# Reordering of the Strassen entry phase of the up-projection across the PE, ACT, DVE and Pool streams

A Trainium2 kernel in raw Bass, reviewed for correctness before it was run.

## The reference

~~~python
import jax, jax.numpy as jnp
from jax import lax
import numpy as np
D_MODEL = 1024
BATCH = 1
SEQ = 512
DEPTH = 1
DEC_BATCH = 1
DEC_SEQ = 512
PAST_LEN = 128
MIX_WIDTH = D_MODEL
MLA_WIDTH = MIX_WIDTH // 2
POOL_WIDTH = MIX_WIDTH - MLA_WIDTH
N_HEADS = 8
QK_NOPE_DIM = 64
QK_ROPE_DIM = 32
QK_HEAD_DIM = QK_NOPE_DIM + QK_ROPE_DIM
V_HEAD_DIM = MLA_WIDTH // N_HEADS
Q_LORA_RANK = D_MODEL // 4
KV_LORA_RANK = D_MODEL // 8
ROPE_THETA = 10000.0
Q_BLOCK = 128
POOL_WINDOWS = (2, 4, 8, 16)
N_POOL_GROUPS = len(POOL_WINDOWS)
POOL_GROUP_DIM = POOL_WIDTH // N_POOL_GROUPS
IN_WIDTH = Q_LORA_RANK + KV_LORA_RANK + QK_ROPE_DIM + POOL_WIDTH
D_FF = 2816
CONV_WIDTH = 3
PLE_DIM = 256
EPS = 1e-6
kernel_name = 'hybrid_mla_pool_encoder'
def _rmsnorm(x, g):
    xf = x.astype(jnp.float32)
    y = xf * lax.rsqrt(jnp.mean(xf * xf, axis=-1, keepdims=True) + EPS)
    return (y * g.astype(jnp.float32)).astype(x.dtype)
def _rope_tables(seq_len, dim, dtype):
    inv = 1.0 / (ROPE_THETA ** (np.arange(0, dim, 2, dtype=np.float32) / dim))
    ang = np.arange(seq_len, dtype=np.float32)[:, None] * inv[None, :]
    emb = np.concatenate([ang, ang], axis=-1)
    return jnp.asarray(np.cos(emb), dtype), jnp.asarray(np.sin(emb), dtype)
def _rope(x, cos, sin):
    half = x.shape[-1] // 2
    rot = jnp.concatenate([-x[..., half:], x[..., :half]], axis=-1)
    return x * cos + rot * sin
def _attend(q_nope, q_rope, k_nope, k_rope, v):
    B, S, H, dn = q_nope.shape
    nb = S // Q_BLOCK
    scale = QK_HEAD_DIM ** -0.5
    def block(args):
        qn, qr = args
        s = jnp.einsum('bqhd,bkhd->bhqk', qn, k_nope) + jnp.einsum('bqhd,bkd->bhqk', qr, k_rope)
        pr = jax.nn.softmax(s.astype(jnp.float32) * scale, axis=-1).astype(v.dtype)
        return jnp.einsum('bhqk,bkhd->bqhd', pr, v)
    qn_b = q_nope.reshape(B, nb, Q_BLOCK, H, dn).transpose(1, 0, 2, 3, 4)
    qr_b = q_rope.reshape(B, nb, Q_BLOCK, H, QK_ROPE_DIM).transpose(1, 0, 2, 3, 4)
    out = lax.map(block, (qn_b, qr_b))
    return out.transpose(1, 0, 2, 3, 4).reshape(B, S, H * V_HEAD_DIM)
def _multiscale_pool(u, pool_w, pool_scale):
    B, S, C = u.shape
    uf = u.astype(jnp.float32)
    cs = jnp.concatenate([jnp.zeros((B, 1, C), jnp.float32), jnp.cumsum(uf, axis=1)], axis=1)
    t = np.arange(S)
    means = []
    for g, w in enumerate(POOL_WINDOWS):
        lo = np.clip(t - w // 2, 0, S)
        hi = np.clip(t - w // 2 + w, 0, S)
        c = cs[:, :, g * POOL_GROUP_DIM:(g + 1) * POOL_GROUP_DIM]
        cnt = jnp.asarray((hi - lo).astype(np.float32))[None, :, None]
        means.append((c[:, hi] - c[:, lo]) / cnt)
    pooled = jnp.stack(means, axis=2)
    diff = (pooled - uf.reshape(B, S, N_POOL_GROUPS, POOL_GROUP_DIM)).astype(u.dtype)
    mixed = jnp.einsum('bsgc,gcd->bsgd', diff, pool_w).reshape(B, S, C)
    return mixed * pool_scale
def _dwconv3(h, conv_w, conv_b):
    hp = jnp.pad(h, ((0, 0), (1, 1), (0, 0)))
    return hp[:, :-2] * conv_w[0] + h * conv_w[1] + hp[:, 2:] * conv_w[2] + conv_b
def _layer(x, p, norm1, w_in, q_a_norm, w_q_b, kv_a_norm, w_kv_b, pool_w, pool_scale, w_out,
           norm2, w_up, conv_w, conv_b, w_down, norm3, w_ple_gate, b_ple_gate, w_ple_proj):
    B, S, _ = x.shape
    h = _rmsnorm(x, norm1) @ w_in
    o1 = Q_LORA_RANK
    o2 = o1 + KV_LORA_RANK
    o3 = o2 + QK_ROPE_DIM
    c_q, c_kv, k_rope, u = h[..., :o1], h[..., o1:o2], h[..., o2:o3], h[..., o3:]
    q = jnp.einsum('bsr,rhd->bshd', _rmsnorm(c_q, q_a_norm), w_q_b)
    kv = jnp.einsum('bsr,rhd->bshd', _rmsnorm(c_kv, kv_a_norm), w_kv_b)
    q_nope, q_rope = q[..., :QK_NOPE_DIM], q[..., QK_NOPE_DIM:]
    k_nope, v = kv[..., :QK_NOPE_DIM], kv[..., QK_NOPE_DIM:]
    cos, sin = _rope_tables(S, QK_ROPE_DIM, x.dtype)
    q_rope = _rope(q_rope, cos[:, None, :], sin[:, None, :])
    k_rope = _rope(k_rope, cos, sin)
    attn = _attend(q_nope, q_rope, k_nope, k_rope, v)
    pool = _multiscale_pool(u, pool_w, pool_scale)
    x = x + jnp.concatenate([attn, pool], axis=-1) @ w_out
    up = _dwconv3(_rmsnorm(x, norm2) @ w_up, conv_w, conv_b)
    gate, val = up[..., :D_FF], up[..., D_FF:]
    x = x + (jax.nn.silu(gate) * val) @ w_down
    g = jax.nn.sigmoid(_rmsnorm(x, norm3) @ w_ple_gate + b_ple_gate)
    x = x + (p @ w_ple_proj) * g
    return x
def _trunk(x, p, norm1, w_in, q_a_norm, w_q_b, kv_a_norm, w_kv_b, pool_w, pool_scale, w_out,
           norm2, w_up, conv_w, conv_b, w_down, norm3, w_ple_gate, b_ple_gate, w_ple_proj, final_norm):
    for i in range(DEPTH):
        x = _layer(x, p[i], norm1[i], w_in[i], q_a_norm[i], w_q_b[i], kv_a_norm[i], w_kv_b[i],
                   pool_w[i], pool_scale[i], w_out[i], norm2[i], w_up[i], conv_w[i], conv_b[i],
                   w_down[i], norm3[i], w_ple_gate[i], b_ple_gate[i], w_ple_proj[i])
    return _rmsnorm(x, final_norm)
def setup_inputs(seed: int = 0) -> dict:
    key = jax.random.key(seed)
    ks = jax.random.split(key, 24)
    f32 = jnp.float32
    def nrm(k, shape, fan_in):
        return jax.random.normal(k, shape, f32) * (fan_in ** -0.5)
    def gain(k, shape):
        return 1.0 + 0.05 * jax.random.normal(k, shape, f32)
    L = DEPTH
    return {
        'x_prompt': jax.random.normal(ks[0], (BATCH, SEQ, D_MODEL), f32),
        'x_sample': jax.random.normal(ks[1], (DEC_BATCH, DEC_SEQ, D_MODEL), f32),
        'p_prompt': jax.random.normal(ks[2], (DEPTH, BATCH, SEQ, PLE_DIM), f32),
        'p_sample': jax.random.normal(ks[3], (DEPTH, DEC_BATCH, DEC_SEQ, PLE_DIM), f32),
        'norm1': gain(ks[4], (L, D_MODEL)),
        'w_in': nrm(ks[5], (L, D_MODEL, IN_WIDTH), D_MODEL),
        'q_a_norm': gain(ks[6], (L, Q_LORA_RANK)),
        'w_q_b': nrm(ks[7], (L, Q_LORA_RANK, N_HEADS, QK_HEAD_DIM), Q_LORA_RANK),
        'kv_a_norm': gain(ks[8], (L, KV_LORA_RANK)),
        'w_kv_b': nrm(ks[9], (L, KV_LORA_RANK, N_HEADS, QK_NOPE_DIM + V_HEAD_DIM), KV_LORA_RANK),
        'pool_w': nrm(ks[10], (L, N_POOL_GROUPS, POOL_GROUP_DIM, POOL_GROUP_DIM), POOL_GROUP_DIM),
        'pool_scale': gain(ks[11], (L, POOL_WIDTH)),
        'w_out': nrm(ks[12], (L, MIX_WIDTH, D_MODEL), MIX_WIDTH),
        'norm2': gain(ks[13], (L, D_MODEL)),
        'w_up': nrm(ks[14], (L, D_MODEL, 2 * D_FF), D_MODEL),
        'conv_w': nrm(ks[15], (L, CONV_WIDTH, 2 * D_FF), CONV_WIDTH),
        'conv_b': 0.02 * jax.random.normal(ks[16], (L, 2 * D_FF), f32),
        'w_down': nrm(ks[17], (L, D_FF, D_MODEL), D_FF),
        'norm3': gain(ks[18], (L, D_MODEL)),
        'w_ple_gate': nrm(ks[19], (L, D_MODEL, D_MODEL), D_MODEL),
        'b_ple_gate': 0.02 * jax.random.normal(ks[20], (L, D_MODEL), f32),
        'w_ple_proj': nrm(ks[21], (L, PLE_DIM, D_MODEL), PLE_DIM),
        'final_norm': gain(ks[22], (D_MODEL,)),
    }
def reference(x_prompt, x_sample, p_prompt, p_sample, norm1, w_in, q_a_norm, w_q_b, kv_a_norm, w_kv_b,
              pool_w, pool_scale, w_out, norm2, w_up, conv_w, conv_b, w_down, norm3, w_ple_gate,
              b_ple_gate, w_ple_proj, final_norm):
    y_prompt = _trunk(x_prompt, p_prompt, norm1, w_in, q_a_norm, w_q_b, kv_a_norm, w_kv_b, pool_w,
                      pool_scale, w_out, norm2, w_up, conv_w, conv_b, w_down, norm3, w_ple_gate,
                      b_ple_gate, w_ple_proj, final_norm)
    y_sample = _trunk(x_sample, p_sample, norm1, w_in, q_a_norm, w_q_b, kv_a_norm, w_kv_b, pool_w,
                      pool_scale, w_out, norm2, w_up, conv_w, conv_b, w_down, norm3, w_ple_gate,
                      b_ple_gate, w_ple_proj, final_norm)
    return (y_prompt, y_sample)
_drawn_inputs = setup_inputs
def setup_inputs(seed=0):
    import zlib
    import numpy as np
    out = dict(_drawn_inputs(seed))
    spreads = {}
    factors = {'q_a_norm': 8.0,
     'kv_a_norm': 8.0,
     'conv_b': 18.047,
     'norm3': 200.0,
     'b_ple_gate': 200.0,
     'pool_scale': 8.0,
     'norm2': 6.879,
     'p_prompt': 2.794,
     'p_sample': 2.796,
     'w_ple_gate': 3.976,
     'w_ple_proj': 2.785}
    for name, (base, spread) in spreads.items():
        noise = np.random.default_rng([zlib.crc32(name.encode()), seed]).standard_normal(out[name].shape)
        drawn = base * np.exp(spread * noise) if base else spread * noise
        out[name] = __import__('jax').numpy.asarray(drawn.astype(out[name].dtype))
    for name, factor in factors.items():
        out[name] = (out[name] * factor).astype(out[name].dtype)
    return out
~~~

## The kernel before

This version passed the check below.

Parts that the change does not touch are left out, as marked.

~~~python
from contextlib import ExitStack
import numpy as np
import concourse.bass as bass
from concourse import mybir
F32 = mybir.dt.float32
F32R = mybir.dt.float32r
ACT = mybir.ActivationFunctionType
ALU = mybir.AluOpType
AX_X = mybir.AxisListType.X
P = 128
D = 1024
S = 512
NSEQ = 2
KT = D // P
TT = S // P
Q_RANK, KV_RANK, ROPE, NOPE, V_DIM, HEADS = 256, 128, 32, 64, 64, 8
HEAD = NOPE + ROPE
POOL_WINDOWS = (2, 4, 8, 16)
PAD = 8
UB = S + 2 * PAD
FF = 2816
FT = FF // P
NPAIR = FT // 2
EPS = 1e-6
LINE = 16
N1 = 4 * 2 * FT
N2, N3, GQ = N1 + KT, N1 + 2 * KT, N1 + 3 * KT
GKV, PSC, BG = GQ + 2, GQ + 3, GQ + 7
NPAR = BG + KT
T_IN, T_POOL, T_ATT, T_OUT = 0, 6, 9, 17
POOL_TILE = {3: 2, 2: 3, 1: 4, 0: 7}
MIX_BANK = (6, 7, 4, 5, 6, 7, 6, 7)
T_UP = T_OUT + NSEQ * KT
T_DN = T_UP
NU = 7 * NPAIR
T_GATE = T_DN + NU
DN_G = (0, None, 2, None, None, 1, None)
DN_S = (None, 1, None, 2, 0, None, 3)
DN_W = ((0, 0), None, (1, 0), None, None, None, (1, 1))
DN_T = (None, 3, None, 1, 0, 2, None)
DN_FRESH = (0, 1, 4)
DN_ADD = ((1, 4), (1, 0), (0, 4), (0, 4), (0, 0), (1, 4))
# ... lines 43 to 46 left out
ACT_TURNED = (1, 3, 5, 7, 9)
ACT_SQUARES = 5
BANK = {"1": 0, "2": 0, "6": 1, "7": 1, "4": 1, "5": 2, "3": 2}
FRESH = ("1", "6", "5")
STEADY = ("1", "6", "5", "2", "7", "3", "4")
UP_SLOT = {"1": 0, "6": 1, "5": 2, "2": 3, "7": 0, "3": 1, "4": 2}
UP_COUNT = {"2": 1, "1": 2, "6": 3, "5": 4, "7": 5, "3": 6, "4": 7}
ENTRY = ("1", "5", "6", "2", "7", "3", "4")
PIECE = {"1": 0, "2": 4, "b": 8, "3": 12, "5": 16, "6": 20, "7": 24, "4": 28}
WHOLE_DONE = (1, 2, 4, 8)
def encoder(nc, x, p_in, w, y, consts):
    with ExitStack() as ctx:
        def sb(name, shape, dt=F32):
            return ctx.enter_context(nc.sbuf_tensor(name, shape, dt))
        def sem(name):
            return ctx.enter_context(nc.semaphore(name))
        par = sb("par", [P, LINE * -(-NPAR // LINE)])
        XT = sb("XT", [P, NSEQ * KT * S])
        XH = sb("XH", [P, NSEQ, KT, S], F32R)
        XL = sb("XL", [P, NSEQ, KT, S], F32R)
        XS = (1, 0)
        xt = XT[:, :].rearrange("p (s k t) -> p s k t", s=NSEQ, k=KT)
        R = sb("R", [P, NSEQ, S])
        ident = sb("ident", [P, P])
        ones = sb("ones", [P, P])
        WR = sb("WR", [P, 2, KT, P])
        WH = sb("WH", [P, 2, KT, P], F32R)
        WL = sb("WL", [P, 2, KT, P], F32R)
        diag = sb("diag", [P, TT, P])
        edge = sb("edge", [P, 4, 2 * PAD])
        V_COL, R_COL, SSX, NB, FS, FV, FR, HALF, CP = 0, 40, 80, 88, 100, 116, 124, 132, 140
        RS, RC = FS, FV
        col = sb("col", [P, LINE * -(-(CP + 32) // LINE)])
        SF = sb("SF", [P, LINE * -(-5124 // LINE)])
        with ExitStack() as tail:
            TL = tail.enter_context(nc.sbuf_tensor("TL", [P, 14 * D], F32))
        GHL = sb("GHL", [P, 2, 2, NSEQ, S], F32R)
        WDHL = sb("WDHL", [P, 2, 2, D], F32R)
        CHL = sb("CHL", [P, 2, 3, NSEQ, S], F32R)
        RB = sb("RB", [P, S])
        ones_r = sb("ones_r", [P, P], F32R)
        RH = sb("RH", [P, LINE], F32R)
        xtok = [v.rearrange("p (a d) -> p a d", a=TT) for v in (SF[:, 0:TT * D], TL[:, 0:TT * D])]
        prow = XT[:, 4096 - 512:4096].rearrange("p (a d) -> p a d", a=4)
        SQ = SF[:, 0:1024].rearrange("p (s t) -> p s t", s=NSEQ)
        SQT = SF[:, 1024:1536]
# ... lines 93 to 96 left out
        PD = XT[:, 0:4096].rearrange("p (s g t) -> p s g t", s=NSEQ, g=4)
        cs = XT[:, 4096:7168].rearrange("p (c s t) -> p c s t", c=3, s=NSEQ)
        PT = XT[:, :].rearrange("p (a k q) -> p a k q", a=4, k=TT)
        PB = [SF[:, 0:512], SF[:, 512:1024], SF[:, 4608:5120]]
        VB = [v.rearrange("p (k d) -> p k d", d=P) for v in (SF[:, 3072:4096], SF[:, 1536:2560])]
        QF = R
        QTMP = SQT
        DR = [SF[:, 2560:3072], diag[:, :, :].rearrange("p t q -> p (t q)")]
        QH, QL = GHL[:, 0], GHL[:, 1]
        KH = WDHL[:, 0].rearrange("p s (h t) -> p s h t", h=2)
        KL = WDHL[:, 1].rearrange("p s (h t) -> p s h t", h=2)
        AR = TL[:, 12 * D:14 * D].rearrange("p (a t) -> p a t", a=4)
        M1C = TL[:, 4 * D:6 * D].rearrange("p (a t) -> p a t", a=4)
        SB = XT[:, 0:4 * S].rearrange("p (a t) -> p a t", a=4)
        TB = XT[:, 4 * S:8 * S].rearrange("p (a t) -> p a t", a=4)
        SG = SF[:, 0:2048].rearrange("p (f s t) -> p f s t", f=2, s=NSEQ)
        CV = SF[:, 2048:3072].rearrange("p (s t) -> p s t", s=NSEQ)
        M5C = SF[:, 3072:4096].rearrange("p (f t) -> p f t", f=2)
        E1 = SF[:, 4096:5120].rearrange("p (f t) -> p f t", f=2)
        RAW = [WR, TL[:, 12 * D:14 * D].rearrange("p (a k m) -> p a k m", a=2, k=KT)]
        def quarter(f, r):
            return RAW[f][:, r // 2, 4 * (r % 2):4 * (r % 2) + 4, :]
        def s1_buf(f):
            return (RB[:, :], R[:, 1, :])[f].rearrange("p (k m) -> p k m", k=4)
        S2 = R[:, 0, :].rearrange("p (k m) -> p k m", k=4)
        def entry_at(kind):
            return 3 if kind == "1" else 8 + ENTRY.index(kind)
        def up_at(kind, f):
# ... lines 125 to 136 left out
        MOVE = {"1": (XH[:, 0, 0:4], XL[:, 0, 0:4]), "2": (XH[:, 0, 4:8], XL[:, 0, 4:8]),
# ... lines 138 to 140 left out
        RAWE = TL[:, 0:2 * D].rearrange("p (a k m) -> p a k m", a=2, k=KT)
        EWH, EWL = (WDHL[:, a].rearrange("p v (k m) -> p v k m", k=KT) for a in range(2))
        PTS = TL[:, 10 * D:12 * D].rearrange("p (a t) -> p a t", a=4)
        PTR = SF[:, 2048:4096].rearrange("p (a t) -> p a t", a=4)
        GH, GL = flat_g[:, 0], flat_g[:, 1]
        sq3 = [SF[:, 2052:2564], SF[:, 2564:3076]]
        ptok = TL[:, 8 * D:10 * D].rearrange("p (s t d) -> p s t d", s=NSEQ, t=TT)
        PLR = SF[:, 3076:3588].rearrange("p (a k m) -> p a k m", a=2, k=2)
        GZ = SF[:, 3588:4612].rearrange("p (a t) -> p a t", a=2)
        GS = [SF[:, 4612:5124], SF[:, 1540:2052]]
        PLH = WDHL[:, 0].rearrange("p k (a m) -> p a k m", m=P)
        PLL = WDHL[:, 1].rearrange("p k (a m) -> p a k m", m=P)
        PH, PL = (CHL[:, :, :, :, :].rearrange("p a c s t -> p (a c s t)")[:, b * D:(b + 2) * D].rearrange("p (k s t) -> p k s t", k=2, s=NSEQ)
                  for b in (0, 2))
        gain_row = TL[:, 0:D]
        OT = TL[:, D:4 * D].rearrange("p (a d) -> p a d", a=3)
        ps = [ctx.enter_context(nc.psum_tensor(f"ps{b}", [P, 512], F32)) for b in range(8)]
        xt_dram = nc.dram_tensor("xt_scratch", (P, NSEQ * KT * S), F32, kind="Internal").ap()
        pt_dram = nc.dram_tensor("pt_scratch", (P, 4 * S), F32, kind="Internal").ap()
        g_dram = nc.dram_tensor("g_scratch", (P, 3 * NPAIR * S), F32, kind="Internal").ap().rearrange("p (j c) -> p j c", j=3)
        s_dram = nc.dram_tensor("s_scratch", (P, NPAIR * 4 * S), F32, kind="Internal").ap()
        t_dram = nc.dram_tensor("t_scratch", (P, NPAIR * 4 * S), F32, kind="Internal").ap()
# ... lines 163 to 310 left out
        def _(sp):
# ... lines 312 to 362 left out
            def load_raw(i, f, r):
                cols = bass.ds(i * 2 * P + (f * P + (r // 2) * FF), P)
                sp.dma_start(quarter(f, r), w["w_up"][4 * P * (r % 2):4 * P * (r % 2 + 1), cols].rearrange("(k p) m -> p k m", p=P)).then_inc(raw_in[f][r % 2], 16)
            def load_first(r):
                sp.dma_start(RAWE[:, r // 2, 4 * (r % 2):4 * (r % 2) + 4, :], w["w_up"][4 * P * (r % 2):4 * P * (r % 2 + 1), (r // 2) * FF:(r // 2) * FF + P].rearrange(
                    "(k p) m -> p k m", p=P)).then_inc(raw_in[0][r % 2], 16)
            def store_x2(piece, s, a, b):
                cols = slice((XS[s] * KT + a) * S, (XS[s] * KT + b) * S)
# ... lines 371 to 423 left out
            for r, count in ((0, 10), (2, 12), (1, 13), (3, 14)):
                sp.wait_ge(uw_lo, count)
                load_raw(1, 1, r)
            sp.wait_ge(b_lo, 32)
            store_g(0, 0)
            for piece in range(4):
# ... lines 430 to 543 left out
        def _(pe):
# ... lines 545 to 838 left out
            def product(kind, f, k_slot, ks=range(4), fresh=False):
                hi, lo = MOVE[kind]
                wh, wl = up_w(WH, k_slot), up_w(WL, k_slot)
                for k in ks:
                    if fresh:
                        pe.wait_ge(b_lo, PIECE[kind] + k + 1)
                    ins = mm3(pe, ps[4 * f + BANK[kind]][:, :], wh[:, k, :], wl[:, k, :], hi[:, k, :], lo[:, k, :],
                              kind in FRESH and k == 0, k == 3, skip=True)
                if ks[-1] == 3:
                    ins.then_inc(m_done, 1)
            def whole(c, ks=range(KT)):
                s, val = divmod(c, 2)
                pe.wait_ge(uw_lo, 7 if val else 3)
                pe.wait_ge(x2_ready, KT + c + 5)
                for k in ks:
                    pe.wait_ge(b_lo, KT * s + k + 1)
                    hi, lo = (XH[:, s, k, :], XL[:, s, k, :]) if s == 0 or k >= 4 else (v[:, k, :] for v in MOVE["b"])
                    ins = mm3(pe, ps[c][:, :], EWH[:, val, k, :], EWL[:, val, k, :], hi, lo, k == 0, k == KT - 1)
                if ks[-1] == KT - 1:
                    ins.then_inc(m_done, 4 if c == 3 else 1)
            def entry(kind):
                idx = ENTRY.index(kind)
# ... lines 861 to 885 left out
            def down(n):
# ... lines 887 to 895 left out
                            pe.wait_ge(m_copied, 4 * NPAIR + m + 1)
                        else:
                            pe.wait_ge(dn_free, 4 * (p - 3) + m + 1)
                    ins = mm3(pe, ps[4 * (p % 2) + m][:, :], wh[:, m, :], wl[:, m, :], GH[:, n % 4, :], GL[:, n % 4, :],
                              k == 0 and p in DN_FRESH, k == NPAIR - 1, skip=True)
                    if k == NPAIR - 1:
                        ins.then_inc(dn_ready, 1)
                if k < NPAIR - 1:
                    ins.then_inc(dn_tile, 1)
            whole(0, range(0, 2))
            pe.wait_ge(sq_sum, 2 * KT - 1)
            pe.wait_ge(x_sq, ACT_SQUARES + 1)
            for t in range(TT):
                pe.matmul(ps[6][:, TT + t:TT + t + 1], SQ[:, 1, t * P:(t + 1) * P], ones[:, 0:1], start=True, stop=False)
                ins = pe.matmul(ps[6][:, TT + t:TT + t + 1], SQT[:, t * P:(t + 1) * P], ones[:, 0:1], start=False, stop=True)
            ins.then_inc(ss_ready, 1)
            whole(0, range(2, KT))
            spread(B_X2 + 1, 5)
            whole(1)
            entry("1")
            whole(2)
            whole(3)
            for kind in ENTRY[1:]:
                entry(kind)
            with pe.Fori(1, NPAIR) as i:
                up(i, 0)
                up(i, 1)
            for n in range(NU - 3):
                down(n)
            pe.wait_ge(sq_sum, 15 + 12)
            sums(6, 0).then_inc(ss_ready, 1)
            for n in range(NU - 3, NU):
                down(n)
            def gate(k):
# ... lines 930 to 936 left out
                for a in range(KT):
                    if m == 0:
                        pe.wait_ge(b_lo, 32 + X3_AT[s, a] + 1)
                    ins = mm3(pe, ps[4 + c][:, :], WH[:, slot(n), a, :], WL[:, slot(n), a, :],
                              XH[:, s, a, :], XL[:, s, a, :], a == 0, a == KT - 1)
# ... lines 942 to 985 left out
        def _(act):
# ... lines 987 to 1003 left out
            def squares(rows):
                for row in rows:
# ... lines 1006 to 1009 left out
                    act.activation(SF[:, 4096:5120], xtok[s][:, t, :], ACT.Square,
                                   accum_out=col[:, SSX + s * TT + t:SSX + s * TT + t + 1]).then_inc(x_sq, 1)
            act.wait_ge(consts_set, 1)
            act.activation(SF[:, 4096:4097], ones[:, 0:1], ACT.Copy)
# ... lines 1014 to 1103 left out
            def exponent(i, u):
# ... lines 1105 to 1107 left out
                act.activation(p_buf(i * 16 + u), s_bank(i * 16 + u)[:, :], ACT.Exp,
                               bias=col[:, NB + u % 4:NB + u % 4 + 1],
                               accum_out=col[:, RS + u:RS + u + 1]).then_inc(exp_done, 1)
            def turned(i, u):
                j, t = divmod(u, TT)
# ... lines 1113 to 1220 left out
            def ring_hi(n, more, free, count):
                act.wait_ge(ring_in[slot(n)], more * 8 + 16 * ((n - T_OUT) // 2 + 1))
                split_w_hi(act, n, free, count)
            def piece_hi(out, raw, free, count):
                act.wait_ge(free, count)
                act.activation(out, raw, ACT.Copy).then_inc(b_hi, 1)
            def up_hi(raw, free, count, slot_free, slot_count, k_slot):
                act.wait_ge(free, count)
                act.wait_ge(slot_free, slot_count)
# ... lines 1230 to 1236 left out
            for m in range(KT - 2):
                ring_hi(T_OUT + KT + m + 2, 0, wo_ready, KT + m + 1)
                if m < 2:
                    for r in range(2):
                        act.wait_ge(raw_in[0][r], 32)
                    act.activation(EWH[:, m], RAWE[:, m], ACT.Copy).then_inc(uw_hi, 3 + m)
                if m >= 2:
                    for k in range(2 * m - 4, 2 * m - 2):
                        piece_hi(XH[:, 0, k, :], xt[:, XS[0], k, :], t_ready, k + 1)
            up_hi(quarter(1, 0), raw_in[1][0], 32, wo_ready, 2 * KT - 1, 0)
            up_hi(s1_buf(1), ws_ready, 2, wo_ready, 2 * KT - 1, 1)
            up_hi(S2, ws_ready, 6, wo_ready, 2 * KT, 2)
            act.wait_ge(x2_ready, 2 * KT)
            act.wait_ge(sq_sum, 2 * KT - 1)
            act.activation(SQT, xt[:, XS[1], KT - 1, :], ACT.Square).then_inc(x_sq, 1)
            up_hi(quarter(1, 1), raw_in[1][1], 32, wo_ready, 2 * KT, 3)
            def copy_m1(i, f, steady=True):
                act.wait_ge(m_done, done_at("1", i, f, steady))
                if steady:
                    act.wait_ge(m_summed, i * 6 + (3 * f - 3))
                act.activation(E1[:, f, :], ps[4 * f][:, :], ACT.Copy).then_inc(m_copied, 1 if steady else 2)
            def copy_m5(i, f, steady=True):
                act.wait_ge(m_done, done_at("5", i, f, steady))
                if steady:
                    act.wait_ge(m_summed, i * 6 + (3 * f - 3))
                act.activation(M5C[:, f, :], ps[4 * f + 2][:, :], ACT.Copy).then_inc(m_copied, 1 if steady else 2)
            def taps_of(q, val, f):
                return col[:, CP + 2 * (2 * q + val) + f:CP + 2 * (2 * q + val) + f + 1]
            def centre(out, bank, val, f):
                act.activation(out, ps[4 * f + bank][:, :], ACT.Identity, scale=taps_of(1, val, f), bias=taps_of(3, val, f)).then_inc(tap1, 1)
            def gate0(i, f, steady=True, copied=False):
                act.wait_ge(cp_ready, i + 1)
                act.wait_ge(m_done, done_at("2", i, f, steady))
                if steady:
                    act.wait_ge(g_out[f], i * 16)
                    if copied:
                        act.wait_ge(s_sum, 1)
                    else:
# ... lines 1275 to 1280 left out
            def gate1(i, f, steady=True):
                act.wait_ge(m_done, done_at("3", i, f, steady))
                centre(SG[:, f, 1, :], 2, 0, f)
            def val0(i, f, steady=True):
                act.wait_ge(m_done, done_at("4", i, f, steady))
                act.wait_ge(g_ready, i * 4 + 2 * f)
                centre(CV[:, 0, :], 1, 1, f)
            def silu(i, f, s):
                act.wait_ge(conv_done, i * 8 + (4 * f + 2 * s + 1))
                act.activation(SG[:, f, s, :], SG[:, f, s, :], ACT.Silu).then_inc(silu_done, 1)
            def whole_centre(c):
                out = (SG[:, 0, 0, :], CV[:, 1, :], SG[:, 0, 1, :], CV[:, 0, :])[c]
                bank, val = (0, 3, 2, 1)[c], c % 2
                act.wait_ge(m_done, WHOLE_DONE[bank])
                centre(out, bank, val, 0)
            for k in range(KT):
                piece_hi((MOVE["b"][0][:, k, :] if k < 4 else XH[:, 1, k, :]), xt[:, XS[1], k, :], t_ready, KT + k + 1)
            for k in range(4):
                piece_hi(XH[:, 1, k, :], xt[:, XS[0], k, :], t_ready, 2 * KT + k + 1)
            copy_m1(0, 1, False)
            up_hi(quarter(1, 2), ws_ready, 4, m_done, entry_at("1"), 0)
            for k in range(4):
                piece_hi(MOVE["6"][0][:, k, :], xt[:, XS[0], k, :], t_ready, 2 * KT + 4 + k + 1)
            act.wait_ge(cp_ready, 1)
            whole_centre(0)
            copy_m5(0, 1, False)
            up_hi(s1_buf(0), ws_ready, 8, m_done, entry_at("5"), 1)
            for k in range(4):
                piece_hi(MOVE["7"][0][:, k, :], xt[:, XS[1], k, :], tp_ready, k + 1)
            up_hi(quarter(1, 3), raw_in[1][1], 32, m_done, entry_at("6"), 2)
            whole_centre(1)
            for k in range(4):
                piece_hi(MOVE["4"][0][:, k, :], xt[:, XS[0], 4 + k, :], t4_ready, k + 1)
            up_hi(quarter(0, 1), raw_in[0][1], 64, m_done, entry_at("2"), 3)
            up_hi(quarter(0, 0), raw_in[0][0], 64, m_done, entry_at("7"), 0)
            for c in range(2, 4):
                whole_centre(c)
            up_hi(S2, ws_ready, 10, m_done, entry_at("3"), 1)
            silu(0, 0, 0)
            silu(0, 0, 1)
            gate0(0, 1, False)
            up_hi(s1_buf(0), ws_ready, 9, m_done, entry_at("4"), 2)
            val1(0, 1, False)
            gate1(0, 1, False)
            silu(0, 1, 0)
            val0(0, 1, False)
            copy_m1(1, 0)
            silu(0, 1, 1)
            def up_block(i, f, more=True, copied=False):
                n, raws = i + f, 4 * (1 - f)
                if not copied:
                    copy_m1(i, f)
                up_hi(quarter(f, 2), ws_ready, i * 8 + (4 * f + 3), m_done, i * 14 + up_at("1", f), UP_SLOT["7"])
                up_hi(quarter(f, 1), ws_ready, i * 8 + (4 * f + 4), m_done, i * 14 + up_at("6", f), UP_SLOT["3"])
                copy_m5(i, f)
                up_hi(quarter(f, 3), raw_in[f][1], i * 32 + 32, m_done, i * 14 + up_at("5", f), UP_SLOT["4"])
                gate0(i, f, copied=copied)
                if more:
                    up_hi(quarter(1 - f, 1), raw_in[1 - f][1], n * 32 + 32, m_done, i * 14 + up_at("2", f), UP_SLOT["2"])
                    up_hi(quarter(1 - f, 0), raw_in[1 - f][0], n * 32 + 32, m_done, i * 14 + up_at("7", f), UP_SLOT["1"])
                val1(i, f)
                gate1(i, f)
                if more:
                    up_hi(S2, ws_ready, i * 8 + (4 * f + 6), m_done, i * 14 + up_at("3", f), UP_SLOT["6"])
                silu(i, f, 0)
                val0(i, f)
                if more:
                    up_hi(s1_buf(1 - f), ws_ready, i * 8 + (4 * f + 5), m_done, i * 14 + up_at("4", f), UP_SLOT["5"])
                silu(i, f, 1)
            up_block(1, 0, copied=True)
            up_block(1, 1)
            with act.Fori(2, NPAIR - 1) as i:
                up_block(i, 0)
# ... lines 1354 to 1356 left out
            def down_w(n):
                act.wait_ge(wd_in[n % 4], 16 * (n // 4 + 2))
                if n < 4:
                    act.wait_ge(m_done, last * 14 + up_at("2734"[n], 1))
                else:
                    act.wait_ge(*unit_done(n - 4))
                act.activation(up_w(WH, d_slot(n)), up_w(WR, d_slot(n)), ACT.Copy).then_inc(w_hi, 1)
            def down_g(n):
                act.wait_ge(g_in[n % 4], 16 * (n // 4 + 2))
                if n < 4:
                    act.wait_ge(m_done, last * 14 + up_at("6", 1))
                else:
                    act.wait_ge(*unit_done(n - 4))
                act.activation(GH[:, n % 4, :], AR[:, n % 4, :], ACT.Copy).then_inc(g_hi, 1)
            copy_m1(last, 1)
            up_hi(quarter(1, 2), ws_ready, last * 8 + 7, m_done, last * 14 + up_at("1", 1), UP_SLOT["7"])
            up_hi(quarter(1, 1), ws_ready, last * 8 + 8, m_done, last * 14 + up_at("6", 1), UP_SLOT["3"])
            copy_m5(last, 1)
            up_hi(quarter(1, 3), raw_in[1][1], last * 32 + 32, m_done, last * 14 + up_at("5", 1), UP_SLOT["4"])
# ... lines 1376 to 1441 left out
            def finish(tiles):
                for t in tiles:
                    for h in range(2):
# ... lines 1445 to 1448 left out
                        act.activation(SQ[:, h, :], f_bank(g)[:, :], ACT.Square,
                                       accum_out=col[:, FS + g:FS + g + 1]).then_inc(f_sq, 1)
            for k in range(2):
                ple_hi(k, m_summed, 6 * NPAIR + 4)
# ... lines 1453 to 1468 left out
        def _(dve):
            def f32(v):
                return v.bitcast(F32)
            dve.memset(ones[:, :], 1.0).then_inc(consts_set, 1)
            dve.memset(col[:, HALF:HALF + 8], -0.5).then_inc(consts_set, 1)
            dve.wait_ge(consts_set, 1)
            dve.tensor_copy(ones_r[:, :], ones[:, :])
# ... lines 1476 to 1521 left out
            for row in range(ACT_SQUARES, NSEQ * TT):
# ... lines 1523 to 1526 left out
                dve.tensor_tensor_reduce(R[:, :, :].rearrange("p s t -> p (s t)"), xtok[s][:, t, :], xtok[s][:, t, :], 1.0, 0.0,
                                         ALU.mult, ALU.add, col[:, SSX + row:SSX + row + 1]).then_inc(x_split, 1)
            dve.wait_ge(x_split, NSEQ * KT + NSEQ * TT - ACT_SQUARES)
            dve.wait_ge(x_sq, ACT_SQUARES)
# ... lines 1531 to 1663 left out
            def inverse(i, s):
                dve.wait_ge(exp_done, i * 16 + 8 * (s + 1))
                if i:
                    dve.wait_ge(dr_ready, i * 2 + s - 1)
                dve.reciprocal(col[:, RC + 8 * s:RC + 8 * s + 8], col[:, RS + 8 * s:RS + 8 * s + 8]).then_inc(rc_ready, 1)
            def scale_rows(i, s):
                dve.wait_ge(o_ready, i * 2 + s + 1)
# ... lines 1671 to 1767 left out
            def norm_x2(s, m):
# ... lines 1769 to 1771 left out
                dve.scalar_tensor_tensor(xt[:, XS[s], m, :], xt[:, XS[s], m, :], par[:, N2 + m:N2 + m + 1], ps[4 + s][:, :],
                                         ALU.mult, ALU.mult).then_inc(t_ready, 1)
            def piece_lo(kind, k, raw):
                dve.wait_ge(b_hi, PIECE[kind] + k + 1)
                hi, lo = MOVE[kind]
                dve.tensor_tensor(lo[:, k, :], raw, f32(hi[:, k, :]), ALU.subtract).then_inc(b_lo, 1)
            def up_lo(raw, k_slot, count):
                dve.wait_ge(uw_hi, count)
                dve.tensor_tensor(up_w(WL, k_slot), raw, f32(up_w(WH, k_slot)), ALU.subtract).then_inc(uw_lo, 1)
# ... lines 1781 to 1816 left out
            def sum_t1(k):
                dve.wait_ge(t_ready, KT + k + 1)
                dve.wait_ge(b_lo, PIECE["1"] + k + 1)
                dve.tensor_tensor(xt[:, XS[0], k, :], xt[:, XS[1], k, :], xt[:, XS[0], k, :], ALU.subtract).then_inc(t_ready, 1)
            def sum_t2(k):
                dve.wait_ge(t_ready, 2 * KT + k + 1)
                dve.wait_ge(b_lo, PIECE["5"] + k + 1)
                dve.tensor_tensor(xt[:, XS[0], k, :], xt[:, XS[1], 4 + k, :], xt[:, XS[0], k, :], ALU.subtract).then_inc(t_ready, 1)
            def sum_t3(k):
                dve.wait_ge(b_lo, PIECE["b"] + k + 1)
                dve.tensor_tensor(xt[:, XS[1], k, :], xt[:, XS[1], 4 + k, :], xt[:, XS[1], k, :], ALU.subtract).then_inc(tp_ready, 1)
            for m in range(KT):
                norm_x2(1, m)
# ... lines 1830 to 1843 left out
            def add_u2(i, f, steady=True):
                dve.wait_ge(m_done, done_at("6", i, f, steady))
                dve.wait_ge(m_copied, copy_at(0, i, f, steady))
                dve.tensor_tensor(ps[4 * f + 1][:, :], ps[4 * f + 1][:, :], E1[:, f, :], ALU.add).then_inc(m_summed, 1 if steady else 2)
            def add_v(i, f, steady=True):
                dve.wait_ge(m_copied, copy_at(1, i, f, steady))
                dve.wait_ge(m_summed, sum_at(0, i, f, steady))
                dve.tensor_tensor(ps[4 * f + 2][:, :], ps[4 * f + 1][:, :], M5C[:, f, :], ALU.add).then_inc(m_summed, 1 if steady else 2)
            def add_c22(i, f, steady=True):
                dve.wait_ge(m_done, done_at("7", i, f, steady))
                if steady:
                    dve.wait_ge(conv_done, i * 8 + (4 * f - 6))
                dve.tensor_tensor(ps[4 * f + 3][:, :], ps[4 * f + 1][:, :], M5C[:, f, :], ALU.add).then_inc(m_summed, 1 if steady else 2)
            def taps_of(q, val, f):
                return col[:, CP + 2 * (2 * q + val) + f:CP + 2 * (2 * q + val) + f + 1]
            def tap_left(i, f, c):
                val, bank = c % 2, (0, 3, 2, 1)[c]
                out = (SG[:, f, 0], CV[:, 1], SG[:, f, 1], CV[:, 0])[c]
                dve.wait_ge(tap1, i * 8 + (4 * f + c + 1))
                dve.scalar_tensor_tensor(out[:, 1:S], ps[4 * f + bank][:, 0:S - 1], taps_of(0, val, f), out[:, 1:S],
                                         ALU.mult, ALU.add).then_inc(tap0, 1)
            def tap_right(i, f, c):
                val, bank = c % 2, (0, 3, 2, 1)[c]
                out = (SG[:, f, 0], CV[:, 1], SG[:, f, 1], CV[:, 0])[c]
# ... lines 1868 to 1872 left out
                dve.wait_ge(conv_done, i * 8 + (4 * f + (4, 2)[s]))
                dve.tensor_tensor(SG[:, f, s, :], SG[:, f, s, :], CV[:, s, :], ALU.mult).then_inc(g_ready, 1)
            for k in range(4):
                sum_t3(k)
                if k < 2:
                    piece_lo("6", 2 + k, xt[:, XS[0], 2 + k, :])
                else:
                    if k == 2:
                        up_lo(quarter(1, 2), 0, 12)
                    piece_lo("7", k - 2, xt[:, XS[1], k - 2, :])
            add_u2(0, 1, False)
            piece_lo("7", 2, xt[:, XS[1], 2, :])
            add_v(0, 1, False)
            up_lo(s1_buf(0), 1, 13)
            piece_lo("7", 3, xt[:, XS[1], 3, :])
            for c in range(2):
                tap_left(0, 0, c)
                tap_right(0, 0, c)
            add_c22(0, 1, False)
            for k in range(2):
                piece_lo("4", k, xt[:, XS[0], 4 + k, :])
            up_lo(quarter(1, 3), 2, 14)
            for k in range(2, 4):
                piece_lo("4", k, xt[:, XS[0], 4 + k, :])
            up_lo(quarter(0, 1), 3, 15)
            up_lo(quarter(0, 0), 0, 16)
            for c in range(2, 4):
                tap_left(0, 0, c)
                tap_right(0, 0, c)
            up_lo(S2, 1, 17)
            product(0, 0, 1)
            product(0, 0, 0)
            tap_left(0, 1, 0)
            tap_right(0, 1, 0)
            up_lo(s1_buf(0), 2, 18)
            for c in range(1, 4):
                tap_left(0, 1, c)
                tap_right(0, 1, c)
            def up_block(i, f, more=True, behind=False):
                base = 7 * f
                up_lo(quarter(f, 2), UP_SLOT["7"], i * 14 + (base + 5))
                add_u2(i, f)
                if not behind:
                    up_lo(quarter(f, 1), UP_SLOT["3"], i * 14 + (base + 6))
                add_v(i, f)
                if behind:
                    up_lo(quarter(f, 1), UP_SLOT["3"], i * 14 + (base + 6))
                up_lo(quarter(f, 3), UP_SLOT["4"], i * 14 + (base + 7))
                if more:
                    up_lo(quarter(1 - f, 1), UP_SLOT["2"], i * 14 + (base + 8))
                add_c22(i, f)
                if behind:
                    product(0, 1, 1)
                    product(0, 1, 0)
                tap_left(i, f, 0)
                if more:
                    up_lo(quarter(1 - f, 0), UP_SLOT["1"], i * 14 + (base + 9))
                tap_right(i, f, 0)
                tap_left(i, f, 1)
                if more:
                    up_lo(S2, UP_SLOT["6"], i * 14 + (base + 10))
                tap_right(i, f, 1)
                tap_left(i, f, 2)
                if more:
                    up_lo(s1_buf(1 - f), UP_SLOT["5"], i * 14 + (base + 11))
                tap_right(i, f, 2)
                tap_left(i, f, 3)
                product(i, f, 1)
                tap_right(i, f, 3)
                product(i, f, 0)
            up_block(1, 0, behind=True)
            up_block(1, 1)
            with dve.Fori(2, NPAIR - 1) as i:
# ... lines 1946 to 1952 left out
            def down_gl(n):
                dve.wait_ge(g_hi, n + 1)
                dve.tensor_tensor(GL[:, n % 4, :], AR[:, n % 4, :], f32(GH[:, n % 4, :]), ALU.subtract).then_inc(g_lo, 1)
            up_lo(quarter(1, 2), UP_SLOT["7"], last * 14 + 12)
            add_u2(last, 1)
            up_lo(quarter(1, 1), UP_SLOT["3"], last * 14 + 13)
            add_v(last, 1)
            up_lo(quarter(1, 3), UP_SLOT["4"], last * 14 + 14)
# ... lines 1961 to 1996 left out
            def x3_low(j):
                s, m = X3[j]
                dve.wait_ge(b_hi, 32 + j + 1)
                dve.scalar_tensor_tensor(XL[:, s, m, :], xt[:, XS[s], m, :], par[:, N3 + m:N3 + m + 1], f32(XH[:, s, m, :]),
                                         ALU.mult, ALU.subtract).then_inc(b_lo, 1)
            def p_low(s):
                for k in range(2):
# ... lines 2004 to 2043 left out
            def finish(tiles):
                def stats(t):
                    dve.wait_ge(f_sq, 2 * t + 2)
                    dve.tensor_tensor(col[:, FV + t:FV + t + 1], col[:, FS + 2 * t:FS + 2 * t + 1],
                                      col[:, FS + 2 * t + 1:FS + 2 * t + 2], ALU.add).then_inc(f_sum, 1)
                    dve.wait_ge(f_sum, t + 1)
                    mean(col[:, FV + t:FV + t + 1], col[:, FV + t:FV + t + 1], D, f_v)
                stats(tiles[0])
                for t in tiles:
# ... lines 2053 to 2057 left out
                    for h in range(2):
                        cols = slice(h * S, (h + 1) * S)
                        dve.scalar_tensor_tensor(OT[:, t % 3, cols], f_bank(2 * t + h)[:, :],
                                                 col[:, FR + t:FR + t + 1], gain_row[:, cols], ALU.mult, ALU.mult).then_inc(f_out, 1)
            def norm3(s):
                dve.wait_ge(ss_ready, 6 + s)
# ... lines 2064 to 2089 left out
        def _(pool):
# ... lines 2091 to 2095 left out
            def root(q, n, count):
                pool.wait_ge(v_ready, count)
                pool.tensor_tensor(col[:, R_COL + 4 * q:R_COL + 4 * q + n], col[:, V_COL + 4 * q:V_COL + 4 * q + n],
                                   col[:, HALF:HALF + n], ALU.pow).then_inc(col_ready, 1)
            pool.wait_ge(win_in[0], 16)
            rot_columns(T_IN, KT)
# ... lines 2102 to 2197 left out
            def place_taps(i, first=False):
                if not first:
                    pool.wait_ge(conv_done, i * 8)
                pool.tensor_copy(col[:, CP:CP + 16].rearrange("p (k f) -> p k f", f=2),
                                 par[:, 0:N1].rearrange("p (k f) -> p k f", f=FT)[:, :, bass.ds(i * 2, 2)]).then_inc(cp_ready, 1)
            def combine(out, a, b, op, count, step=1):
                pool.tensor_tensor(out, a, b, op).then_inc(ws_ready, step)
                pool.wait_ge(ws_ready, count)
            with pool.Fori(0, KT) as m:
                squares(0, m, x2_ready, m + 1, m + 1)
            root(B_X2, 4, 5)
            place_taps(0, first=True)
            for r in range(2):
                pool.wait_ge(raw_in[1][r], 32)
            combine(s1_buf(1), quarter(1, 2), quarter(1, 3), ALU.add, 2, step=2)
            combine(quarter(1, 2), quarter(1, 0), quarter(1, 2), ALU.subtract, 4, step=2)
            combine(S2, s1_buf(1), quarter(1, 0), ALU.subtract, 6, step=2)
            combine(s1_buf(0), quarter(1, 1), S2, ALU.subtract, 8, step=2)
            with pool.Fori(0, KT - 1) as m:
                squares(1, m, x2_ready, m + (KT + 1), m + (KT + 1))
            root(B_X2 + 1, 4, 6)
            pool.wait_ge(b_lo, PIECE["7"] + 4)
            for k in range(4):
                pool.tensor_tensor(xt[:, XS[0], 4 + k, :], xt[:, XS[0], 4 + k, :], xt[:, XS[0], k, :], ALU.subtract).then_inc(t4_ready, 1)
            pool.wait_ge(uw_lo, 13)
            pool.wait_ge(b_lo, 32)
            def up_sums(i, f, paired=False):
                n, base, wide = i * 8, 4 * f, 7 * f
                for r in range(2):
                    pool.wait_ge(raw_in[f][r], i * 32 + 32)
                pool.wait_ge(uw_lo, i * 14 + (wide - 8))
                combine(s1_buf(f), quarter(f, 2), quarter(f, 3), ALU.add, n + (base + 1))
                pool.wait_ge(uw_lo, i * 14 + (wide - 4))
                combine(S2, s1_buf(f), quarter(f, 0), ALU.subtract, n + (base + 2))
                combine(quarter(f, 2), quarter(f, 0), quarter(f, 2), ALU.subtract, n + (base + 3))
                if paired:
                    s_pair_copied(i - 1)
                pool.wait_ge(uw_lo, i * 14 + (wide + 1))
                combine(quarter(f, 1), quarter(f, 1), S2, ALU.subtract, n + (base + 4))
            def sum_s(out, a, b, op, count):
                pool.tensor_tensor(out, a, b, op).then_inc(s_sum, 1)
# ... lines 2239 to 2310 left out
_WEIGHTS = ["norm1", "w_in", "q_a_norm", "w_q_b", "kv_a_norm", "w_kv_b", "pool_w", "pool_scale", "w_out", "norm2",
# ... lines 2312 to 2324 left out
def kernel(**inputs):
# ... lines 2326 to 2329 left out
    def dram(name, a):
        a = np.ascontiguousarray(a)
        arrays[f"in_{name}"] = a
        return nc.dram_tensor(f"in_{name}", a.shape, mybir.dt.from_np(a.dtype), kind="ExternalInput").ap()
# ... lines 2334 to 2337 left out
    y = [nc.dram_tensor(f"out_{i}", (S, D), F32, kind="ExternalOutput").ap() for i in range(NSEQ)]
# ... lines 2339 to 2342 left out
~~~

## The change

The change shortens the entry into the up-projection by filling stalls on each engine. PE interleaves three k-steps of the first plain product with the small square-sum matmuls, and ACT loads the Silu table early. ACT also prepares the "7" operand pieces sooner and mixes the next weight splits with the "4" pieces. DVE and the second tile's last taps, products and Silu are reordered to match, and one Pool wait is dropped so that the next weight sums start earlier.

~~~diff
--- before.py
+++ after.py
@@ -907,10 +907,12 @@
             pe.wait_ge(x_sq, ACT_SQUARES + 1)
             for t in range(TT):
                 pe.matmul(ps[6][:, TT + t:TT + t + 1], SQ[:, 1, t * P:(t + 1) * P], ones[:, 0:1], start=True, stop=False)
                 ins = pe.matmul(ps[6][:, TT + t:TT + t + 1], SQT[:, t * P:(t + 1) * P], ones[:, 0:1], start=False, stop=True)
+                if t < TT - 1:
+                    whole(0, [2 + t])
             ins.then_inc(ss_ready, 1)
-            whole(0, range(2, KT))
+            whole(0, range(5, KT))
             spread(B_X2 + 1, 5)
             whole(1)
             entry("1")
             whole(2)
@@ -1249,8 +1251,9 @@
             act.wait_ge(x2_ready, 2 * KT)
             act.wait_ge(sq_sum, 2 * KT - 1)
             act.activation(SQT, xt[:, XS[1], KT - 1, :], ACT.Square).then_inc(x_sq, 1)
             up_hi(quarter(1, 1), raw_in[1][1], 32, wo_ready, 2 * KT, 3)
+            act.activation(col[:, FR:FR + 1], ones[:, 0:1], ACT.Silu)
             def copy_m1(i, f, steady=True):
                 act.wait_ge(m_done, done_at("1", i, f, steady))
                 if steady:
                     act.wait_ge(m_summed, i * 6 + (3 * f - 3))
@@ -1302,31 +1305,33 @@
             for k in range(4):
                 piece_hi(MOVE["6"][0][:, k, :], xt[:, XS[0], k, :], t_ready, 2 * KT + 4 + k + 1)
             act.wait_ge(cp_ready, 1)
             whole_centre(0)
+            for k in range(3):
+                piece_hi(MOVE["7"][0][:, k, :], xt[:, XS[1], k, :], tp_ready, k + 1)
             copy_m5(0, 1, False)
             up_hi(s1_buf(0), ws_ready, 8, m_done, entry_at("5"), 1)
-            for k in range(4):
-                piece_hi(MOVE["7"][0][:, k, :], xt[:, XS[1], k, :], tp_ready, k + 1)
+            piece_hi(MOVE["7"][0][:, 3, :], xt[:, XS[1], 3, :], tp_ready, 4)
             up_hi(quarter(1, 3), raw_in[1][1], 32, m_done, entry_at("6"), 2)
             whole_centre(1)
             for k in range(4):
                 piece_hi(MOVE["4"][0][:, k, :], xt[:, XS[0], 4 + k, :], t4_ready, k + 1)
-            up_hi(quarter(0, 1), raw_in[0][1], 64, m_done, entry_at("2"), 3)
-            up_hi(quarter(0, 0), raw_in[0][0], 64, m_done, entry_at("7"), 0)
-            for c in range(2, 4):
-                whole_centre(c)
+                if k == 0:
+                    up_hi(quarter(0, 1), raw_in[0][1], 64, m_done, entry_at("2"), 3)
+                if k == 1:
+                    up_hi(quarter(0, 0), raw_in[0][0], 64, m_done, entry_at("7"), 0)
+            whole_centre(2)
             up_hi(S2, ws_ready, 10, m_done, entry_at("3"), 1)
+            whole_centre(3)
+            up_hi(s1_buf(0), ws_ready, 9, m_done, entry_at("4"), 2)
             silu(0, 0, 0)
             silu(0, 0, 1)
             gate0(0, 1, False)
-            up_hi(s1_buf(0), ws_ready, 9, m_done, entry_at("4"), 2)
             val1(0, 1, False)
             gate1(0, 1, False)
             silu(0, 1, 0)
             val0(0, 1, False)
             copy_m1(1, 0)
-            silu(0, 1, 1)
             def up_block(i, f, more=True, copied=False):
                 n, raws = i + f, 4 * (1 - f)
                 if not copied:
                     copy_m1(i, f)
@@ -1334,8 +1339,10 @@
                 up_hi(quarter(f, 1), ws_ready, i * 8 + (4 * f + 4), m_done, i * 14 + up_at("6", f), UP_SLOT["3"])
                 copy_m5(i, f)
                 up_hi(quarter(f, 3), raw_in[f][1], i * 32 + 32, m_done, i * 14 + up_at("5", f), UP_SLOT["4"])
                 gate0(i, f, copied=copied)
+                if copied:
+                    silu(0, 1, 1)
                 if more:
                     up_hi(quarter(1 - f, 1), raw_in[1 - f][1], n * 32 + 32, m_done, i * 14 + up_at("2", f), UP_SLOT["2"])
                     up_hi(quarter(1 - f, 0), raw_in[1 - f][0], n * 32 + 32, m_done, i * 14 + up_at("7", f), UP_SLOT["1"])
                 val1(i, f)
@@ -1884,29 +1891,28 @@
             piece_lo("7", 2, xt[:, XS[1], 2, :])
             add_v(0, 1, False)
             up_lo(s1_buf(0), 1, 13)
             piece_lo("7", 3, xt[:, XS[1], 3, :])
+            up_lo(quarter(1, 3), 2, 14)
             for c in range(2):
                 tap_left(0, 0, c)
                 tap_right(0, 0, c)
             add_c22(0, 1, False)
             for k in range(2):
                 piece_lo("4", k, xt[:, XS[0], 4 + k, :])
-            up_lo(quarter(1, 3), 2, 14)
-            for k in range(2, 4):
-                piece_lo("4", k, xt[:, XS[0], 4 + k, :])
             up_lo(quarter(0, 1), 3, 15)
+            piece_lo("4", 2, xt[:, XS[0], 6, :])
             up_lo(quarter(0, 0), 0, 16)
-            for c in range(2, 4):
-                tap_left(0, 0, c)
-                tap_right(0, 0, c)
+            piece_lo("4", 3, xt[:, XS[0], 7, :])
+            tap_left(0, 0, 2)
+            tap_right(0, 0, 2)
             up_lo(S2, 1, 17)
+            tap_left(0, 0, 3)
+            tap_right(0, 0, 3)
+            up_lo(s1_buf(0), 2, 18)
             product(0, 0, 1)
             product(0, 0, 0)
-            tap_left(0, 1, 0)
-            tap_right(0, 1, 0)
-            up_lo(s1_buf(0), 2, 18)
-            for c in range(1, 4):
+            for c in range(2):
                 tap_left(0, 1, c)
                 tap_right(0, 1, c)
             def up_block(i, f, more=True, behind=False):
                 base = 7 * f
@@ -1915,13 +1921,19 @@
                 if not behind:
                     up_lo(quarter(f, 1), UP_SLOT["3"], i * 14 + (base + 6))
                 add_v(i, f)
                 if behind:
+                    tap_left(0, 1, 2)
+                    tap_right(0, 1, 2)
                     up_lo(quarter(f, 1), UP_SLOT["3"], i * 14 + (base + 6))
+                    tap_left(0, 1, 3)
+                    tap_right(0, 1, 3)
+                    add_c22(i, f)
                 up_lo(quarter(f, 3), UP_SLOT["4"], i * 14 + (base + 7))
                 if more:
                     up_lo(quarter(1 - f, 1), UP_SLOT["2"], i * 14 + (base + 8))
-                add_c22(i, f)
+                if not behind:
+                    add_c22(i, f)
                 if behind:
                     product(0, 1, 1)
                     product(0, 1, 0)
                 tap_left(i, f, 0)
@@ -2219,9 +2231,8 @@
             pool.wait_ge(b_lo, PIECE["7"] + 4)
             for k in range(4):
                 pool.tensor_tensor(xt[:, XS[0], 4 + k, :], xt[:, XS[0], 4 + k, :], xt[:, XS[0], k, :], ALU.subtract).then_inc(t4_ready, 1)
             pool.wait_ge(uw_lo, 13)
-            pool.wait_ge(b_lo, 32)
             def up_sums(i, f, paired=False):
                 n, base, wide = i * 8, 4 * f, 7 * f
                 for r in range(2):
                     pool.wait_ge(raw_in[f][r], i * 32 + 32)
~~~

## The check

The check is the build for the chip, then a run in the instruction-level simulator with its race detector on. The run must end, and the outputs must be finite and agree with the reference within bounds. The ways it can end:

A. it passes
B. a data race: two accesses to the same memory (SBUF, PSUM or DRAM) that nothing orders, a PSUM bank conflict among them
C. a semaphore race: a wait that different increments can meet, or an increment or clear that is not ordered with a wait and can change what the wait sees
D. deadlock or hang: instructions wait on each other for ever, whether the build finds the cycle, the simulator stops, or the run times out
E. NaN or inf turns up in an output or on the way
F. wrong values: finite, but they differ from the reference by more than the check allows
G. a read of memory that was never written or still holds another tile's data, or an access out of bounds
H. the build refuses the kernel: no space, an operand or instruction that the hardware rules do not allow, or a check of the builder such as low-precision accumulation
I. the chip stops the program with an error

## The review, before the run

**PE.** `whole(0, [2 + t])` accumulates in `ps[0]`, while the small sums use columns of `ps[6]`. The Trainium skill's "PSUM — Partial Sum Buffer" says a starting matmul clears written-bits only in its own bank, so the two groups do not disturb each other. `ins` still names the last small matmul when `ss_ready` is incremented.

That increment now also needs `b_lo` 5. `x_sq` 6 comes after ACT has issued all eight "1"/"2" highs. A cycle would need DVE to wait on `ss_ready` before its fifth low piece. That DVE code is not shown, so a small risk remains.

**Silu preload.** `col[:, FR]` is column 124, which is also `RC + 8`. The softmax reciprocals were consumed before the first `wo_ready` increment, and ACT has already waited for `wo_ready` 2*KT. The final norm rewrites the column much later. Safe.

**Counts.** ACT still gives `uw_hi` 12 to 18 and `b_hi` 25 to 32 in the old order, and DVE consumes them in that order.
- PE reaches `m_done` 3 after entry "1", 4 and 8 after `whole(2)` and `whole(3)`, then 9 to 14.
- "4" needs `b_lo` 32, `uw_lo` 14 and `add_c22`. DVE reaches these with nothing beyond `m_done` 12. No cycle.
- S2 (`m_done` 13) and `s1_buf(0)` (`m_done` 14) come after that. No cycle.

**Late taps and Silu.** `tap_left(0, 1, 2)` and `tap_left(0, 1, 3)` need `tap1` 7 and 8, both issued before `copy_m1(1, 0)`. `silu(0, 1, 1)` needs `conv_done` 7, which follows `add_v(1, 0)`, and ACT has done `copy_m5(1, 0)` by then. `gate0(1, 0)` needs `cp_ready` 2, so `conv_done` 8. It also needs `s_sum` 1, which should require only tile 0's products. `val1(1, 0)` still follows the Silu that its predecessor's product needs.

**Dropped Pool wait.** `up_sums(1, 0)` writes `RB`, `R[:, 0]` and `WR`. These are covered by `uw_lo` 13, 10 and 15. Pool had already waited for `b_lo` 28, and none of these buffers holds a piece. Safe.

**Least trusted: the early `piece_hi(MOVE["7"][0][:, k, :], ..., tp_ready, k + 1)` for k = 0..2.** Its only explicit wait is `tp_ready`. Before, it followed `copy_m5(0, 1, False)`, whose `m_done` 9 also proved `whole(3)` finished. Now the last PE fact ACT holds is `m_done` 3, from `copy_m1` and `up_hi(quarter(1, 2), ...)`. `whole_centre(0)` asks for only 1.

`tp_ready` comes from `sum_t3`, which waits for `b_lo` of piece "b". That proves "b" was produced, not that PE has read it. `piece_lo("7", 0)` and `piece_lo("7", 1)` inherit the same missing order.

The MOVE entry for "7" is not shown, so its place is worked out from space.
- Allocations total about 53,100 floats per partition, nearly all of the usable 208 KiB.
- `XH`/`XL` hold four pieces. `GHL`, `WDHL` and the first 4D of `CHL` are left for "6", "7" and "4"; the rest of `CHL` is `RAW[1]`.
- `down_g` reuses `GH` after product "6", so "6" is `GHL`.
- "7" is therefore in `WDHL` or `CHL`.
- `WDHL` holds `EWH`/`EWL`, read through `whole(3)`.
- "b", also read through `whole(3)`, most likely occupies `CHL[0:4D]`, the only other free F32R space of that size.

In either place ACT and DVE overwrite operands that `whole(2)` and `whole(3)` read, with no semaphore between them. Timing may keep the values right, but the accesses are unordered. It is safe only if "b" lives elsewhere and "7" is in `CHL`.

Chances: A 0.35, B 0.50, C 0.02, D 0.08, E 0.01, F 0.02, G 0.01, H 0.01, I 0.00.

Forecast: B.

## The result

The version failed with a data race.

~~~text
RaceCondition: Single-core race (core 0)
WRITE(WDHL) without proper synchronization with prior op READ(WDHL) which is PE instruction #1752, but this WRITE is only synchronized with PE instructions through #1750.
Prior Instruction I-3001 :  PE Matmult out=[dt.float32@ps2_set:[[512, 128], [1, 512]]] in=[dt.float32r@CHL_set+2048:[[6144, 128], [1, 512]], dt.float32r@WDHL_set:[[4096, 128], [1, 128]]] start_tensor_calc=False stop_tensor_calc=False tile_size=(128, 128) tile_position=(0, 0) 
Current Instruction I-5927 : ACT Activation wait:S[t3_ready]>=1 out=[dt.float32r@WDHL_set:[[4096, 128], [1, 512]]] in=[dt.float32@XT_set:[[8192, 128], [1, 512]], 0, 1, 0] func=ActivationFunctionType.Copy  update:S[b_hi]++1
~~~

## The repair

A later version passed the same check. Against the failing version:

~~~diff
--- before.py
+++ after.py
@@ -1300,18 +1300,19 @@
                 piece_hi((MOVE["b"][0][:, k, :] if k < 4 else XH[:, 1, k, :]), xt[:, XS[1], k, :], t_ready, KT + k + 1)
             for k in range(4):
                 piece_hi(XH[:, 1, k, :], xt[:, XS[0], k, :], t_ready, 2 * KT + k + 1)
             copy_m1(0, 1, False)
             up_hi(quarter(1, 2), ws_ready, 4, m_done, entry_at("1"), 0)
             for k in range(4):
                 piece_hi(MOVE["6"][0][:, k, :], xt[:, XS[0], k, :], t_ready, 2 * KT + 4 + k + 1)
             act.wait_ge(cp_ready, 1)
             whole_centre(0)
+            act.wait_ge(m_done, WHOLE_DONE[3])
             for k in range(3):
                 piece_hi(MOVE["7"][0][:, k, :], xt[:, XS[1], k, :], tp_ready, k + 1)
             copy_m5(0, 1, False)
             up_hi(s1_buf(0), ws_ready, 8, m_done, entry_at("5"), 1)
             piece_hi(MOVE["7"][0][:, 3, :], xt[:, XS[1], 3, :], tp_ready, 4)
             up_hi(quarter(1, 3), raw_in[1][1], 32, m_done, entry_at("6"), 2)
             whole_centre(1)
             for k in range(4):
                 piece_hi(MOVE["4"][0][:, k, :], xt[:, XS[0], 4 + k, :], t4_ready, k + 1)
~~~

## Why

**The fault.** ACT now writes the first "7" piece into `WDHL` while PE may still be reading the entry weights from it. In the failing version this loop stands directly after `whole_centre(0)`:

`for k in range(3):`
`piece_hi(MOVE["7"][0][:, k, :], xt[:, XS[1], k, :], tp_ready, k + 1)`

The tool's current instruction is its k = 0 trip. It waits for a count of 1 and reads `XT` at offset 0, and `xt[:, XS[1], 0, :]` starts there because `XS = (1, 0)`. It writes `WDHL` at offset 0, 512 wide. The tool calls the semaphore `t3_ready`. The code's variable is `tp_ready`, whose creation falls in lines left out.

The prior read has output `ps2`, so it belongs to `whole(2)`, where `divmod(2, 2)` gives s = 1 and val = 0. Its 128-wide operand at `WDHL` offset 0 is `EWH[:, 0, 0, :]`, because `EWH` is a view of `WDHL[:, 0]`. The other operand, `CHL_set+2048`, is one half of piece "b" for k = 0.

**What ACT knew about PE.** `m_done` counts in PE's order. `whole(0)` gives 1, `whole(1)` gives 2, `entry("1")` gives 3, `whole(2)` gives 4, and `whole(3)` adds 4 to reach 8. Before the moved loop, ACT's highest wait is `entry_at("1")`, which is 3. `whole_centre(0)` asks only for `WHOLE_DONE[0]`, which is 1.

ACT was therefore ordered after `entry("1")` and nothing later. This fits the message: synchronized through #1750, while the read is #1752. The wait on `tp_ready` adds nothing. `sum_t3` waits for `b_lo` of piece "b", which shows that "b" was produced, not that PE has finished with it or with `EWH`.

In the version before, all four "7" pieces followed `copy_m5(0, 1, False)`. That waits for `m_done` of entry "5". `entry_at("5")` is 8 + 1 = 9, which PE reaches only after `whole(3)`. Moving three pieces above that call removed the ordering, although nothing in the moved lines mentions it.

**The repair.** The one added line is `act.wait_ge(m_done, WHOLE_DONE[3])`, a wait for 8. It stands before the loop, so every read of `EWH` and `EWL` by `whole(0)` to `whole(3)` is finished before the first "7" piece is written.

The wait also covers DVE. `piece_lo("7", ...)` waits for the matching `b_hi`, which ACT raises only after the new wait. This is a real ordering and so a cure, not a silencing of the checker.

A wait for 4 would cover the read that the tool named, but not the val = 1 weights that `whole(3)` reads (not run). `whole(3)` needs nothing that ACT issues after the new wait, and the repaired version ran to the end.

The rest of the change stayed in place in the version that passed: the interleaved `whole(0, [2 + t])`, the early `Silu`, the reordered taps and the dropped Pool wait. None of it belongs to this fault.

**Not settled.** The message names one pair. If the "7" highs lie one after another, k = 1 covers val 0, k = 4..7, and k = 2 covers the first half of val 1, which `whole(3)` reads. The layout falls in lines left out. Whether the simulated timing would actually have damaged a value is not shown either.

## On a chip

Yes, it could do harm: ACT would replace entry weights that PE has yet to load for `whole(2)`, or possibly `whole(3)`, and the products would be wrong. This rests on the code and on the Trainium skill's "Trainium Architecture — The Big Picture", which says the engines run independent streams ordered only by semaphores; whether ACT really gets there first on a chip was not run.

## The review in hindsight

The review forecast B and named the cause. The deciding step was "Now the last PE fact ACT holds is `m_done` 3", set beside "That proves "b" was produced, not that PE has read it". It asked what the old position after `copy_m5` had proved, and found that `m_done` 9 had covered `whole(3)`.

Its reconstruction of the storage also held where the tool shows it. The tool places the first "7" piece in `WDHL`, one of the two places the review left open, and the "b" operand in `CHL`, which the review called most likely. The suspicions it closed, among them the dropped Pool wait and the early `Silu`, were left unchanged in the version that passed.

It kept 0.35 for a pass because the `MOVE` entries for "7" and "b" fall in lines left out. That is a fair reserve and not a flaw.

## What to carry to other kernels

When an instruction is moved earlier in an engine's stream, list every wait it used to stand behind, including those inside neighbouring helper calls, and ask what each proved about the buffer it writes. A wait that shows its input is ready does not by itself show that the old contents of its output have been read. Where one buffer serves under several view names, find the last reader under the earlier name on each engine and check that a wait covers the count which that reader raises.
